# A change to a kernel

A Trainium2 kernel in raw Bass. Each change is traced through the code before it is run; then its result is given, and at the end why.

## The inputs

From the reference program:

~~~python
D_MODEL = 1024
BATCH = 1
SEQ = 256
DEPTH = 2
CHUNK = 64
N_BRANCH = 3
POOL_GROUPS = 4
POOL_GW = 128
POOL_W = POOL_GROUPS * POOL_GW
POOL_WINDOWS = (2, 4, 8, 16)
ML_HEADS = 4
ML_DH = 128
ML_W = ML_HEADS * ML_DH
CONV_W = 4
FOX_HEADS = 8
FOX_DH = 64
FOX_W = FOX_HEADS * FOX_DH
Q_BLOCK = 128
D_FF = 2816
N_EXPERTS = 8
TOP_K = 2
D_FF_EXPERT = 3584
MOE_BLOCK = 128
NORM_EPS = 1e-6
IN_SIZES = (POOL_W, ML_W, ML_W, ML_W, ML_W, ML_HEADS, ML_HEADS, FOX_W, FOX_W, FOX_W, FOX_HEADS, N_BRANCH * D_MODEL)
IN_W = sum(IN_SIZES)
N_DENSE = (DEPTH + 1) // 2
N_MOE = DEPTH // 2
DEPTH_2 = 1
HEAD_DIM = 64
RWKV_HEADS = 6
RWKV_W = RWKV_HEADS * HEAD_DIM
D_DECAY_LORA = 64
D_AAA_LORA = 64
D_GATE_LORA = 128
RWKV_SPLITS = (RWKV_W, RWKV_W, RWKV_W, D_DECAY_LORA, D_AAA_LORA, D_GATE_LORA)
RWKV_COLS = sum(RWKV_SPLITS)
GN_EPS = 64e-5
NSA_Q_HEADS = 6
NSA_KV_GROUPS = 2
NSA_Q_PER_KV = NSA_Q_HEADS // NSA_KV_GROUPS
NSA_W = NSA_Q_HEADS * HEAD_DIM
NSA_N_BRANCH = 3
CMP_LEN = 32
def setup_inputs(seed=0):
    out = dict(first_inputs(seed))
    for name, value in second_inputs(seed + 1).items():
        if name != "x":
            out[name + "_2"] = value
    return out
def setup_inputs(seed=0):
    import zlib
    import numpy as np
    out = dict(_drawn_inputs(seed))
    spreads = {}
    factors = {'ml_b_i': 64.0,
     'post_mix_norm_2': 3.577,
     'pre_ffn_norm_2': 3.566,
     'post_ffn_norm_2': 18.462,
     'rw_k_k_2': 27.071,
     'rw_k_a_2': 4.239,
     'rw_gn_w_2': 4.492,
     'rw_gn_b_2': 5.612,
     'cmp_pe_k_2': 64.0,
     'cmp_pe_v_2': 8.0,
     's5_lam_re_2': 64.0,
     's5_lam_im_2': 26.096,
     's5_log_dt_2': 27.136,
     's5_b_re_2': 37.088,
     's5_b_im_2': 36.808,
     's5_c_re_2': 35.6,
     's5_c_im_2': 36.2,
     'conv_b_2': 3.63,
     'ple_norm_2': 35.787}
    for name, (base, spread) in spreads.items():
        noise = np.random.default_rng([zlib.crc32(name.encode()), seed]).standard_normal(out[name].shape)
        drawn = base * np.exp(spread * noise) if base else spread * noise
        out[name] = __import__('jax').numpy.asarray(drawn.astype(out[name].dtype))
    for name, factor in factors.items():
        out[name] = (out[name] * factor).astype(out[name].dtype)
    return out
~~~

## The kernel

This version passes the check below. Parts that the changes do not touch are left out, as marked.

~~~python
from contextlib import ExitStack
import numpy as np
import concourse.bass as bass
from concourse import mybir
F32 = mybir.dt.float32
I32 = mybir.dt.int32
ALU = mybir.AluOpType
ACT = mybir.ActivationFunctionType
AX = mybir.AxisListType
P = 128
T = 256
TT = T // P
# ... lines 13 to 38 left out
        self.sem, self.n = sem, 0
    def on(self, ins, by=1):
        ins.then_inc(self.sem, by)
        self.n += by
        return ins
class Engine:
    def __init__(self, eng, own):
        self.e, self.own = eng, Signal(own)
# ... lines 47 to 52 left out
class Machine:
# ... lines 54 to 57 left out
        sem = lambda name: ctx.enter_context(nc.semaphore(name))
# ... lines 59 to 74 left out
        self.ring = self.sb("ring", [P, SLOTS, SLAB])
# ... lines 76 to 81 left out
    def signals(self, n):
        got = self.pools[self.turn][self.taken:self.taken + n]
        self.taken += n
        assert len(got) == n, "more semaphores than a pool has"
        return [Signal(s) for s in got]
    def sem(self):
        return self.signals(1)[0].sem
# ... lines 89 to 111 left out
        _, kt, n = self.plan[i]
# ... lines 113 to 226 left out
def param_source(a, name, at, n):
    if name in ("conv_w_2", "conv_b_2"):
        v = flat(a[name])
        return v[at * P:(at + n) * P].rearrange("(r p) -> r p", p=P)
    v = flat(a[name]) if at is None else flat(a[name][at])
    return v.rearrange("(r p) -> r p", p=P)
def setup(m):
# ... lines 234 to 251 left out
    m.at = {}
    with ExitStack() as ctx:
        xin = m.sb("xin", [P, TT, D], ctx=ctx)
        chain, consts, t_done = m.signals(3)
        n_tab = []
        for t, table in enumerate(PARAM_ROWS):
            r = 0
            for name, at, n in table:
                m.at[(name, at or 0)] = (t, r)
# ... lines 261 to 264 left out
            def _(sp):
                for t in range(TT):
                    sp.dma_start(xin[:, t, :], a["x"][0, t * P:(t + 1) * P, :]).then_inc(m.load_in[5 * t], 16)
                m.issue(sp, 2)
                m.ahead = 4
            @block.scalar
            def _(act):
                act.wait_ge(consts.sem, 1)
                m.table_rows = load_table(m, act, 0)
            @block.gpsimd
            def _(g):
                k = Engine(g, chain.sem)
                k.step(g.memset(ptab, 0.0), consts)
                k.step(g.memset(m.ident[:], 0.0))
                k.step(g.affine_select(out=m.ident[:], in_=m.ident[:], compare_op=ALU.not_equal, fill=1.0, base=0,
                                       pattern=[[-1, P]], channel_multiplier=1), consts)
                k.step(g.memset(m.ones[:], 1.0))
                k.step(g.memset(m.eps[:, 0:1], EPS))
                k.step(g.memset(m.eps[:, 1:2], GN_EPS))
                k.step(g.memset(m.quarter[:], 1.0 / 32))
                x = m.quarter[:].rearrange("p (j n) -> p j n", j=4)
                k.step(g.affine_select(out=x, in_=x, compare_op=ALU.is_ge, fill=0.0, base=0, pattern=[[-32, 4], [0, 64]],
                                       channel_multiplier=1))
                k.step(g.affine_select(out=x, in_=x, compare_op=ALU.is_ge, fill=0.0, base=31, pattern=[[32, 4], [0, 64]],
                                       channel_multiplier=-1))
            @block.tensor
            def _(pe):
                pe.wait_ge(consts.sem, 2)
                for t in range(TT):
                    pe.wait_ge(m.load_in[5 * t], 16)
                    for k in range(KD):
                        j = t * KD + k
                        ins = pe.transpose(m.bank[1 + j // 4][:, (j % 4) * P:(j % 4 + 1) * P],
                                           xin[:, t, k * P:(k + 1) * P], m.ident[:])
                        t_done.on(ins)
                pe.wait_ge(m.load_in[8], 16)
                t_done.on(pe.transpose(m.bank[0][:, 0:KD], ptab[0:KD, 0, :], m.ident[0:KD, 0:KD]))
            @block.vector
            def _(v):
                for j in range(4):
                    v.wait_ge(t_done.sem, 4 * (j + 1))
                    t, c = j // 2, (j % 2) * 4
                    v.tensor_copy(m.xT[:, c:c + 4, t * P:(t + 1) * P],
                                  m.bank[1 + j][:].rearrange("p (k n) -> p k n", k=4))
                v.wait_ge(t_done.sem, 17)
                v.tensor_copy(m.param[:, 0, 0:KD], m.bank[0][:, 0:KD])
        m.end_block()
def load_table(m, act, t):
    r = 0
    for name, at, k in PARAM_ROWS[t]:
        alone = t == 0 and r == 0
        act.dma_start(m.ptab[r:r + k, t, :], param_source(m.a, name, at, k)).then_inc(m.load_in[8 if alone else 1], 16)
# ... lines 317 to 328 left out
def turn_rest(m, block, ctx):
    counts = m.sb("counts", [P, 16], I32, ctx=ctx)
    turned, chain, fixed, counted = m.signals(4)
    @block.tensor
    def _(pe):
        pe.wait_ge(m.load_in[1], 16 * (m.table_rows + 1))
        for t in range(4):
            ins = pe.transpose(m.bank[5][:, t * P:(t + 1) * P], m.ptab[:, t, :], m.ident[:])
        ins.then_inc(turned.sem, 1)
    @block.scalar
    def _(act):
        act.wait_ge(turned.sem, 1)
        flat_ = m.param[:].rearrange("p t r -> p (t r)")
        act.activation(flat_[:, KD:], m.bank[5][:, KD:], ACT.Copy)
# ... lines 343 to 373 left out
    def _(v):
        k = Engine(v, counted.sem)
        v.wait_ge(fixed.sem, 1)
        k.step(v.tensor_copy(m.invcnt[:], counts[:]))
        k.step(v.reciprocal(m.invcnt[:], m.invcnt[:]))
        k.step(v.tensor_reduce(m.rowmod[:, 8:10], m.rowmod[:, 0:8].rearrange("p (a b) -> p b a", b=2), AX.X, ALU.add))
def par(m, name, at=0, j=0, n=1):
    t, r = m.at[(name, at)]
    return m.param[:, t, r + j:r + j + n]
def rmsnorm(m, src, dst, name, l=0, tmp=None, add_to=None, tiles=KD, width=D, extra=None):
    nc = m.nc
    with ExitStack() as ctx:
        sq = m.sb("norm_sq", [P, tiles, T], ctx=ctx)
        rstd, wide = m.sb("norm_rstd", [P, T // 4], ctx=ctx), m.sb("norm_wide", [P, T], ctx=ctx)
        sq_ready, sum_ready, root_ready, wide_ready, spread, vchain = m.signals(6)
        with nc.Block() as block:
            @block.scalar
            def _(act):
                act.activation(sq[:], src, ACT.Square).then_inc(sq_ready.sem, 1)
                act.wait_ge(sum_ready.sem, 1)
                act.activation(rstd[:], m.bank[7][:, 0:T // 4], ACT.Sqrt, scale=1.0 / width, bias=m.eps[:, 0:1]).then_inc(root_ready.sem, 1)
            @block.tensor
            def _(pe):
                pe.wait_ge(sq_ready.sem, 1)
                for k in range(tiles):
                    for j in range(4):
                        m.mm(pe, m.bank[7][32 * j:32 * j + 32, 0:T // 4], m.ones[:, 0:32], sq[:, k, 64 * j:64 * j + 64], k == 0,
                             k == tiles - 1, sum_ready if k == tiles - 1 and j == 3 else None)
                pe.wait_ge(wide_ready.sem, 1)
                pe.matmul(m.bank[6][:, 0:T], m.ones[:], wide[:], start=True, stop=True).then_inc(spread.sem, 1)
            @block.vector
            def _(v):
                k_ = Engine(v, vchain.sem)
                v.wait_ge(root_ready.sem, 1)
                k_.step(v.reciprocal(rstd[:], rstd[:]))
                k_.step(v.tensor_tensor(wide[:].rearrange("p (j n) -> p j n", j=4), m.quarter[:].rearrange("p (j n) -> p j n", j=4),
                                        rstd[:].rearrange("p (j n) -> p j n", j=1).broadcast_to([P, 4, T // 4]), ALU.mult), wide_ready)
                v.wait_ge(spread.sem, 1)
                for k in range(tiles):
                    to = dst[:, k, :] if add_to is None else sq[:, k, :]
                    ins = v.scalar_tensor_tensor(out=to, in0=src[:, k, :], scalar=par(m, name, l, k), in1=m.bank[6][:, 0:T],
                                                 op0=ALU.mult, op1=ALU.mult)
                    if add_to is not None:
                        k_.step(ins)
                        v.tensor_tensor(add_to[:, k, :], add_to[:, k, :], sq[:, k, :], ALU.add)
# ... lines 419 to 421 left out
            def _(sp):
                m.prefetch(sp)
        m.end_block()
def stay_awake(m, pe, bank, n):
    for _ in range(n):
# ... lines 427 to 438 left out
def projections(m, jobs, evacuate, vector_extra=None, extra=None):
    nc = m.nc
    pair_ready, pair_out = m.signals(2)
# ... lines 442 to 447 left out
        def _(pe):
            for i, (j, q, key, rhs, kt, outs, last) in enumerate(pairs):
                w = m.slab(pe, key) if isinstance(key, tuple) else key
                if i >= 4:
                    pe.wait_ge(pair_out.sem, i - 3)
                for h, (c, n) in enumerate(outs):
                    for k in range(kt):
                        end = h == len(outs) - 1 and k == kt - 1
                        m.mm(pe, m.bank[i % 4][0:n, h * T:(h + 1) * T], w[:, k, c:c + n], rhs[:, k, :],
                             k == 0, k == kt - 1, pair_ready if end else None)
                if last and isinstance(key, tuple):
                    m.done_with_slab()
            m.settle(pe, pair_ready)
        @block.vector
        def _(v):
            for i, (j, q, key, rhs, kt, outs, last) in enumerate(pairs):
                v.wait_ge(pair_ready.sem, i + 1)
                for h, (c, n) in enumerate(outs):
                    ins = evacuate(v, j, q + h, m.bank[i % 4][0:n, h * T:(h + 1) * T])
                pair_out.on(ins)
        @block.sync
        def _(sp):
            m.prefetch(sp)
# ... lines 471 to 473 left out
def first_projections(m, l, jobs, put, small_loads):
    nc = m.nc
    pairs = [(key, q, last) for key in jobs for q, last in ((0, False), (2, True))]
    with ExitStack() as ctx:
# ... lines 478 to 480 left out
        sq_ready, xg_ready, sum_ready, root_ready, wide_ready, spread, r_ready, pair_ready, pair_out, vchain = m.signals(10)
# ... lines 482 to 507 left out
            def _(act):
                for h in range(0 if l else 2):
                    act.activation(m.hT[:, 4 * h:4 * h + 4, :], m.xT[:, 4 * h:4 * h + 4, :], ACT.Square).then_inc(sq_ready.sem, 1)
                act.wait_ge(sum_ready.sem, 1)
                act.activation(rstd[:], m.bank[7][:, 0:T // 4], ACT.Sqrt, scale=1.0 / D, bias=m.eps[:, 0:1]).then_inc(root_ready.sem, 1)
                act.wait_ge(spread.sem, 1)
                act.activation(r[:], m.bank[6][:, 0:T], ACT.Copy).then_inc(r_ready.sem, 1)
# ... lines 515 to 537 left out
            def _(sp):
                m.prefetch(sp)
        m.end_block()
def token_major(m, jobs):
    nc = m.nc
    ready, out = m.signals(2)
    with nc.Block() as block:
        @block.tensor
        def _(pe):
            i = 0
            for key, dst, c0, n in jobs:
                w = m.slab(pe, key)
                for t in range(TT):
                    if i >= 4:
                        pe.wait_ge(out.sem, i - 3)
                    for k in range(KD):
                        m.mm(pe, m.bank[i % 4][:, 0:n], m.hT[:, k, t * P:(t + 1) * P], w[:, k, c0:c0 + n], k == 0,
                             k == KD - 1, ready if k == KD - 1 else None)
                    i += 1
                m.done_with_slab()
            m.settle(pe, ready)
        @block.vector
        def _(v):
            i = 0
            for key, dst, c0, n in jobs:
                for t in range(TT):
                    v.wait_ge(ready.sem, i + 1)
                    out.on(v.tensor_copy(dst[:, t, :], m.bank[i % 4][:, 0:n]))
                    i += 1
        @block.sync
        def _(sp):
            m.prefetch(sp)
# ... lines 570 to 572 left out
class Filler:
# ... lines 574 to 577 left out
    def start(self):
        self.made0, self.moved0 = self.made, self.moved
        self.ready, self.out = self.m.signals(2)
# ... lines 581 to 647 left out
                def _(act):
                    w = a["w_in"][l]
                    act.dma_start(wsm[:, :, 0:8], rows(w, C_MLI, 8)).then_inc(m.load_in[2], 16)
                    act.dma_start(wsm[:, :, 8:16], rows(w, C_FXF, 8)).then_inc(m.load_in[2], 16)
                    act.dma_start(wgrp[:], a["pool_w_grp"][l].rearrange("g c d -> c g d")).then_inc(m.load_in[2], 16)
                    act.wait_ge(m.load_in[2], 48 * (l + 1))
                    if l == 0:
                        load_rest(m, act)
# ... lines 656 to 674 left out
def local_mixers(m, l, u, cs, dT, wgrp, wsm, y_pool, raw, qk, mv, mo, fq, gi, gf, ff):
    nc = m.nc
    with ExitStack() as ctx:
# ... lines 678 to 680 left out
        vchain, achain, d_ready, pool_ready, conv_ready, exp_ready, ln_ready, one_in, plus_ready, mv_ready, mv_out, \
            pre_ready, pre_in, pair_ready = m.signals(14)
        half = lambda b, i: m.bank[b][:, i * T:(i + 1) * T]
        pairs = [("mlo", 0, 3), ("mlo", 1, 4), ("fxq", 0, 7), ("fxq", 1, 0)]
        with nc.Block() as block:
            @block.gpsimd
            def _(g):
                g.memset(one[:], 1.0).then_inc(one_in.sem, 1)
# ... lines 689 to 718 left out
            def _(act):
# ... lines 720 to 735 left out
                act.wait_ge(conv_ready.sem, 1)
# ... lines 737 to 742 left out
            def _(v):
# ... lines 744 to 766 left out
                def taps(first, last):
                    for tap in range(first, last):
# ... lines 769 to 776 left out
                        k.step(ins, conv_ready if tap == CONV_W - 1 else None)
# ... lines 778 to 796 left out
            def _(sp):
                m.prefetch(sp)
        m.end_block()
def mlstm(m, l, ctx, qk, mv, mo, gi, gf, y_ml, fill):
# ... lines 801 to 811 left out
    vchain, achain, stats, gt_ready, gt_out, bc_ready, e_ready, w_ready, qk_ready, p_ready, nd_ready, h_ready, sq_ready, \
        ms_ready, rs_ready, floor_ready, den_ready, head_out = m.signals(18)
# ... lines 814 to 926 left out
        def _(sp):
            m.prefetch(sp)
    m.end_block()
def attention(m, name, ctx, heads, put, fill=None, early=None):
    nc = m.nc
    n = len(heads)
    S = m.sb(f"S_{name}", [P, 2, 384], ctx=ctx)
# ... lines 934 to 937 left out
    sc_ready, vchain, s_ready, max_ready, x_ready, p_ready, pt_ready, pt_out, o_ready, o_out = m.signals(10)
# ... lines 939 to 1019 left out
            def _(g):
                early.weigh(g)
# ... lines 1022 to 1041 left out
        def _(sp):
            m.prefetch(sp)
# ... lines 1044 to 1059 left out
class Early:
    def __init__(self, m, gates, br, router=None):
        self.m, self.gates, self.br, self.router = m, gates, br, router
    def start(self):
        self.sig_ready, self.chain = self.m.signals(2)
# ... lines 1065 to 1072 left out
    def gated(self, eng, k, tiles):
        merged, ml = (x[:, tiles, :] for x in self.br)
        eng.wait_ge(self.sig_ready.sem, 1)
        k.step(eng.tensor_tensor(merged, merged, gate_of(self.gates, 0, 0)[:, tiles, :], ALU.mult))
        eng.wait_ge(self.sig_ready.sem, 2)
        k.step(eng.tensor_tensor(ml, ml, gate_of(self.gates, 0, 1)[:, tiles, :], ALU.mult))
        k.step(eng.tensor_tensor(merged, merged, ml, ALU.add))
def merge(m, l, ctx, y_fox, gates, br, router):
    merged, ml = br
    tmp = m.sb(f"gated_{l}", [P, 2, T], ctx=ctx)
    br_ready, sig_ready, br_out, ml_out, vchain, tile_done, pair_ready = m.signals(7)
    added, sq_done, xg_done, sums_ready, part_out, tok_ready, root_ready, turned = m.signals(8)
# ... lines 1085 to 1139 left out
        def _(act):
            for b in (1, 0, 2):
                act.activation(gate_of(gates, 1, b), gate_of(gates, 1, b), ACT.Sigmoid).then_inc(sig_ready.sem, 1)
            if router:
                act.activation(router.idle, m.eps[:, 0:1], ACT.Sqrt)
            squares = router.sq if router else m.hT
            for q in range(4):
                act.wait_ge(added.sem, q + 1)
                act.activation(squares[:, 2 * q:2 * q + 2, :], m.xT[:, 2 * q:2 * q + 2, :], ACT.Square).then_inc(sq_done.sem, 1)
            if router:
                act.wait_ge(tok_ready.sem, 1)
                act.activation(router.r, m.bank[1][:, 0:32].rearrange("p (t n) -> p t n", t=TT)[:, :, N_EXPERTS], ACT.Sqrt,
                               scale=1.0 / D, bias=m.eps[:, 0:1]).then_inc(root_ready.sem, 1)
        @block.gpsimd
        def _(g):
            g.wait_ge(sig_ready.sem, 1)
            g.tensor_tensor(ml[:, 4:8, :], ml[:, 4:8, :], gate_of(gates, 1, 1), ALU.mult).then_inc(ml_out.sem, 1)
# ... lines 1157 to 1194 left out
        def _(sp):
            if router:
                sp.dma_start(router.w[:, :, 0:N_EXPERTS], m.a["moe_w_router"][0].rearrange("(k p) e -> p k e", p=P))\
                    .then_inc(m.load_in[3], 16)
            m.prefetch(sp)
# ... lines 1200 to 1226 left out
class Weights:
    def __init__(self, w, t3, t2, t4):
        self.b = in_quarters(w)
        self.t3, self.t2, self.t4 = (shaped(x, self.b[0, 0]) for x in (t3, t2, t4))
    def of(self, p):
        b = self.b
        return {1: b[0, 0], 2: b[1, 0], 3: b[1, 1], 4: self.t4, 5: b[0, 1], 6: self.t2, 7: self.t3}[p]
    def make3(self, v):
        return v.tensor_tensor(self.t3, self.b[1, 1], self.b[0, 1], ALU.subtract)
    def make1(self, v):
        return v.tensor_tensor(self.b[0, 1], self.b[0, 1], self.b[0, 0], ALU.subtract)
    def make2(self, v):
        return v.tensor_tensor(self.t2, self.t3, self.b[0, 0], ALU.add)
    def make4(self, v):
        return v.tensor_tensor(self.t4, self.b[1, 0], self.t2, ALU.subtract)
FFN_GROUPS = tuple(min(512, D_FF - s) // P for s in range(0, D_FF, 512))
DOWN_ORDER = (0, 1, 2, 3, 5, 4)
PRODUCTS = (1, 5, 6, 2, 7, 3, 4)
FIRST_PRODUCTS = (1, 2, 5, 6, 7, 3, 4)
DOWN_PRODUCTS = (1, 6, 7, 4, 5, 3, 2)
def gated_ffn(m, name, norm, l, keys, conv=None, post=None, extra=None, spare=None):
    nc = m.nc
    groups = FFN_GROUPS
    NG, H = len(groups), KD // 2
# ... lines 1251 to 1263 stand in the diff
        rstd, wide, r = sb("rstd", T // 4), sb("wide", T), sb("r", T)
        act, S_h, S_d, p5 = sb("act", D_FF // P, T), sb("sums", 4, H, P), sb("act_sums", 4, 2, P), sb("p5", 4 * P)
        pieces = [m.ring[:, SLOTS - 1, i * 1024:(i + 1) * 1024] for i in range(4)]
        pieces += [m.ring[:, spare, i * 1024:(i + 1) * 1024] for i in range(2)] if spare is not None else \
            [sb("weight_sums_a", 1024), sb("weight_sums_b", 1024)]
        tbuf = [pieces[2 * i:2 * i + 2] for i in range(3)]
        C = [sb("c", 2, 4, T), xg.rearrange("p k n -> p (k n)").rearrange("p (a f n) -> p a f n", a=2, f=4)]
        to = m.ring[:, spare, 2048:4096].rearrange("p (a b n) -> p a b n", a=2, b=4) if conv else None
        S_raw = act[:, 14:22, :].rearrange("p k n -> p (k n)").rearrange("p (s k n) -> p s k n", s=4, k=H)
        raw, hid = Seven(xg, S_raw), Seven(m.hT[:], S_h)
        ads = [S_d, S_h.rearrange("p s k n -> p (s k n)")[:, 0:4 * 2 * P].rearrange("p (s k n) -> p s k n", s=4, k=2)]
        def down_tokens(j):
            f, n = 4 * DOWN_ORDER[j], groups[DOWN_ORDER[j]]
            return Seven(act[:, f:f + n, :], ads[j % 2][:, :, 0:n // 2, :])
        def pair(g):
            w = [m.slab_view(m.number[(keys[h], g * 512)]) for h in range(2)]
# ... lines 1280 to 1285 stand in the diff
        acc = {1: m.bank[6], 6: m.bank[7], 7: m.bank[0], 4: m.bank[1], 5: m.bank[3], 3: m.bank[4], 2: m.bank[5]}
        four = lambda b: b[:].rearrange("p (c n) -> p c n", c=4)
        quart = lambda x, c, t: x[:, 4 * c:4 * c + 4, t * P:(t + 1) * P]
        hq, xq = (lambda c, t: quart(m.hT, c, t)), (lambda c, t: quart(m.xT, c, t))
        def cq(g, c, t):
            n = groups[g] // 2
            return C[g % 2][:, :, c * n:(c + 1) * n, t * P:(t + 1) * P]
        def ps(g, p):
            n = groups[g] // 2
            return bank_of(g, p)[:, 0:2 * n * P].rearrange("p (a f n) -> p a f n", a=2, f=n)
        h_out, last_sq, last_sums, last_root, last_wide, last_spread, p_turned, p_in, embedded, u1_in, p5_used = m.signals(11)
        with nc.Block() as block:
            @block.tensor
            def _(pe):
                def product(g, p, halves=(0, 1)):
                    n, X, W = groups[g] // 2, hid if g else raw, pair(g)
                    for h in halves:
                        for f in range(n):
                            for k in range(H):
                                if post and g == 0 and p in (1, 2) and h == 0 and f == 0:
                                    pe.wait_ge(xg_ready.sem, k + 1 + (4 if p == 2 else 0))
                                c = (h * n + f) * P
                                m.mm(pe, bank_of(g, p)[:, c:c + P], W[h].of(p)[:, k, f * P:(f + 1) * P], X.tokens(p)[:, k, :],
                                     p in (1, 2, 5) and h == 0 and f == 0 and k == 0, k == H - 1,
                                     prod_done if h and f == n - 1 and k == H - 1 else None, skip_group_check=True)
                def down(j, p):
                    X, W = down_tokens(j), down_weights(j)
                    kt = groups[DOWN_ORDER[j]] // 2
                    for c in range(4):
                        for k in range(kt):
                            m.mm(pe, acc[p][:, c * P:(c + 1) * P], W.of(p)[:, k, c * P:(c + 1) * P], X.tokens(p)[:, k, :],
                                 j == 0 and c == 0 and k == 0, j == NG - 1 and k == kt - 1,
                                 prod_done if c == 3 and k == kt - 1 else None, skip_group_check=True)
                if post:
                    stay_awake(m, pe, 5, 2)
                    pe.wait_ge(wide_ready.sem, 1)
                    spread.on(pe.matmul(m.bank[6][:, 0:T], m.ones[:], wide, start=True, stop=True))
                    stay_awake(m, pe, 5, 4)
                for g in range(NG):
                    for h in range(2):
                        m.slab(pe, (keys[h], g * 512))
                    if g == 1:
                        pe.wait_ge(h_ready.sem, KD)
                    for p in order(g):
# ... lines 1330 to 1336 stand in the diff
                            pe.wait_ge(c_out.sem, g - 1)
                        if p == 2 and g >= 2:
                            pe.wait_ge(b_out.sem, g - 1)
                        if p == 3 or g == 0 and p == 7:
                            pe.wait_ge(p5_out.sem, g + 1)
                        if g == 0 and p == 7:
                            pe.wait_ge(s_ready.sem, Seven.S_NEEDED[3])
                            product(g, 3, (0,))
                        if p in (6, 7, 4):
                            pe.wait_ge(a_out.sem, 4 * g + (6, 7, 4).index(p) + 1)
                        product(g, p, (1,) if g == 0 and p == 3 else (0, 1))
                        if g == 0 and p == 1:
                            if post:
                                pe.wait_ge(sq_ready.sem, KD)
                            quarter_sums(m, pe, m.hT, KD, sum_ready)
                        if g == 0 and p == 5:
                            pe.wait_ge(wide_ready.sem, 2 if post else 1)
                            spread.on(pe.matmul(m.bank[6][:, 0:T], m.ones[:], wide, start=True, stop=True))
                    for h in range(2):
                        m.done_with_slab()
                    if post and g == 2:
                        pe.wait_ge(m.load_in[4], 16)
# ... lines 1359 to 1366 left out
                for j in range(NG):
                    m.slab(pe, (keys[2], DOWN_ORDER[j] * 512))
                    pe.wait_ge(act_ready.sem, acts[DOWN_ORDER[j]])
                    for p in DOWN_PRODUCTS:
                        if p in Seven.S_NEEDED:
                            pe.wait_ge(s_ready.sem, 8 + 4 * j + Seven.S_NEEDED[p])
                        if p in T_OF:
                            pe.wait_ge(t_ready.sem, td_at(j, T_OF[p]))
                        if j == 0 and p == 7:
                            pe.wait_ge(a_out.sem, 4 * (NG - 1))
                        if j == 0 and p == 4:
                            pe.wait_ge(b_out.sem, NG - 1)
                        if j == 0 and p == 5:
                            pe.wait_ge(a_out.sem, 4 * NG)
                        if j == 0 and p == 3:
                            pe.wait_ge(b_out.sem, NG)
                        if j == 0 and p == 2:
                            pe.wait_ge(c_out.sem, NG)
# ... lines 1385 to 1402 left out
                m.settle(pe, prod_done)
            @block.scalar
            def _(act_e):
                root = lambda n: act_e.activation(rstd, m.bank[7][:, 0:T // 4], ACT.Sqrt, scale=1.0 / D,
                                                  bias=m.eps[:, 0:1]).then_inc(root_ready.sem, 1)
                def copy_a(g, p, c, t):
                    act_e.wait_ge(prod_done.sem, at(g, p))
# ... lines 1410 to 1416 left out
                def copy_p5(g):
                    act_e.wait_ge(prod_done.sem, at(g, 5))
# ... lines 1419 to 1431 left out
                def first_tap(g, f):
# ... lines 1433 to 1439 left out
                    for h in range(2):
                        row = h * (D_FF // P) + n
                        ins = act_e.activation(to[:, h, n % 4, :], C[g % 2][:, h, f, :], ACT.Identity, scale=conv[0](2, row),
                                               bias=conv[1](row))
                    tap_ready.on(ins)
                def gelu(g, f):
# ... lines 1446 to 1448 left out
                    act_e.wait_ge(conv_ready.sem, n + 1)
# ... lines 1450 to 1465 left out
                for g in range(NG + 1):
                    short = g == NG - 1
                    if conv and g:
# ... lines 1469 to 1473 left out
                    if 1 <= g < NG:
                        copy_first(g)
                    if conv and g:
# ... lines 1477 to 1482 left out
                    if 1 <= g < NG:
                        copy_p5(g)
                    if conv and g:
# ... lines 1486 to 1490 left out
                    if g < NG:
                        copy_a(g, 6, 1, 0)
                    if conv and g:
# ... lines 1494 to 1498 left out
                    if g < NG:
                        copy_a(g, 7, 1, 1)
                    if conv and short:
                        first_tap(g - 1, 3)
                    if g < NG:
                        copy_a(g, 4, 0, 1)
                    if conv and short:
# ... lines 1506 to 1510 left out
                act_e.wait_ge(prod_done.sem, dn(NG - 1, 1))
                if post:
                    act_e.activation(hq(0, 0), four(acc[1]), ACT.Copy)
                u1_in.on(act_e.activation(hq(1, 0), four(acc[1]), ACT.Copy))
                if post:
                    act_e.activation(r[:, 0:1], m.eps[:, 0:1], ACT.Sqrt)
                for i, c in enumerate((4, 0)):
                    act_e.wait_ge(h_out.sem, i + 1)
                    if post:
                        last_sq.on(act_e.activation(xg[:, c:c + 4, :], m.hT[:, c:c + 4, :], ACT.Square))
                    else:
                        act_e.activation(m.hT[:, c:c + 4, :], m.xT[:, c:c + 4, :], ACT.Square)
                if post:
                    act_e.wait_ge(last_sums.sem, 1)
                    last_root.on(act_e.activation(rstd, m.bank[0][:, 0:T // 4], ACT.Sqrt, scale=1.0 / D, bias=m.eps[:, 0:1]))
            @block.vector
            def _(v):
                k = Engine(v, vchain.sem)
                def root(n):
                    v.wait_ge(root_ready.sem, n)
                    k.step(v.reciprocal(rstd, rstd))
                    k.step(widen(m, v, wide, rstd), wide_ready)
                def make31(g):
                    for h in range(2):
# ... lines 1535 to 1560 stand in the diff
                def down4(j):
                    if j < 2:
                        v.wait_ge(prod_done.sem, at(NG - 1, 4))
                    v.wait_ge(t_ready.sem, td_at(j, 2))
                    t_ready.on(down_weights(j).make4(v))
                def down_sums(j):
                    v.wait_ge(act_ready.sem, acts[DOWN_ORDER[j]])
                    if j >= 2:
                        v.wait_ge(prod_done.sem, dn(j - 2, 3))
                    elif j:
                        v.wait_ge(prod_done.sem, at(NG - 1, 4))
                    down_tokens(j).sum_tokens(v, k, s_ready)
                def add_c00(g):
                    v.wait_ge(prod_done.sem, at(g, 2))
                    v.wait_ge(a_out.sem, 4 * g + 1)
                    b_out.on(v.tensor_tensor(cq(g, 0, 0), cq(g, 0, 0), ps(g, 2), ALU.add))
                def add_c01(g):
                    v.wait_ge(prod_done.sem, at(g, 3))
                    v.wait_ge(a_out.sem, 4 * g + 2)
                    c_out.on(v.tensor_tensor(cq(g, 1, 0), cq(g, 1, 0), ps(g, 3), ALU.add))
                def add_c11(g):
                    v.wait_ge(a_out.sem, 4 * g + 3)
# ... lines 1583 to 1598 left out
                def taps(g, f):
                    n = 4 * g + f
                    v.wait_ge(tap_ready.sem, n + 1)
                    for j in (1, 0):
                        d = 2 - j
                        for h in range(2):
                            x = to[:, h, n % 4, :]
                            ins = v.scalar_tensor_tensor(out=x[:, d:], in0=C[g % 2][:, h, f, 0:T - d],
                                                         scalar=conv[0](j, h * (D_FF // P) + n), in1=x[:, d:],
                                                         op0=ALU.mult, op1=ALU.add)
                        k.step(ins, None if j else conv_ready)
                def gate_times(g, f):
                    n = 4 * g + f
                    v.wait_ge(sig_ready.sem, n + 1)
                    act_ready.on(v.tensor_tensor(act[:, n, :], to[:, 0, n % 4, :], to[:, 1, n % 4, :], ALU.mult))
                if post:
                    root(1)
                    v.wait_ge(spread.sem, 1)
                    for c in range(0, KD, 2):
                        two, x = C[0][:, 0, 0:2, :], m.xT[:, c:c + 2, :]
                        k.step(v.tensor_tensor(two, m.hT[:, c:c + 2, :], compact(m.bank[6][:, 0:T], 2), ALU.mult))
                        k.step(v.tensor_tensor(x, x, two, ALU.add), x_ready)
                make31(0)
                if post:
# ... lines 1623 to 1630 stand in the diff
                v.wait_ge(h_ready.sem, KD)
                hid.sum_tokens(v, k, s_ready)
                for g in range(NG):
                    if g == 1:
# ... lines 1635 to 1641 stand in the diff
                        for f in range(groups[g - 1]):
                            taps(g - 1, f)
                            if f:
                                gate_times(g - 1, f - 1)
# ... lines 1646 to 1659 stand in the diff
                    add_c11(g)
                if conv:
                    gate_times(NG - 2, 1)
                else:
                    times_up(NG - 1)
                down4(0)
                late = {1: ((NG - 2, 2),), 2: ((NG - 2, 3),), 3: ((NG - 1, 0), (NG - 1, 1))} if conv else {}
                for j in range(1, NG):
                    for g, f in late.get(j, ()):
                        taps(g, f)
                        gate_times(g, f)
                    down_sums(j)
                    down321(j)
                    down4(j)
                done = lambda p: v.wait_ge(prod_done.sem, dn(NG - 1, p))
                v.wait_ge(u1_in.sem, 1)
                if not post:
                    k.step(v.tensor_tensor(xq(0, 0), xq(0, 0), four(acc[1]), ALU.add))
                done(6)
                k.step(v.tensor_tensor(hq(1, 0), hq(1, 0), four(acc[6]), ALU.add))
                done(7)
                k.step(v.tensor_tensor(hq(1, 1), hq(1, 0), four(acc[7]), ALU.add))
                done(4)
                k.step(v.tensor_tensor(hq(0, 1), hq(1, 1), four(acc[4]), ALU.add))
                if not post:
                    v.tensor_tensor(xq(0, 1), xq(0, 1), hq(0, 1), ALU.add)
                done(5)
                v.tensor_tensor(hq(1, 1), hq(1, 1), four(acc[5]), ALU.add)
                k.step(v.tensor_tensor(hq(1, 0), hq(1, 0), four(acc[5]), ALU.add), p5_used)
                if not post:
                    v.tensor_tensor(xq(1, 1), xq(1, 1), hq(1, 1), ALU.add)
                done(3)
                ins = v.tensor_tensor(hq(1, 0), hq(1, 0), four(acc[3]), ALU.add)
                if not post:
                    k.step(ins)
                    ins = v.tensor_tensor(xq(1, 0), xq(1, 0), hq(1, 0), ALU.add)
                k.step(ins, h_out)
                for c in range(4, KD if not post else 4):
                    v.tensor_scalar(xg[:, c, :], m.xT[:, c, :], par(m, "mix_norm_g", 1, c), None, ALU.mult)
                done(2)
                to_ = hq if post else xq
                k.step(v.tensor_tensor(to_(0, 0), to_(0, 0), four(acc[2]), ALU.add), h_out)
                for c in range(0 if not post else 4, 4):
                    v.tensor_scalar(xg[:, c, :], m.xT[:, c, :], par(m, "mix_norm_g", 1, c), None, ALU.mult)
                if post:
# ... lines 1705 to 1710 stand in the diff
            def _(sp):
                m.prefetch(sp)
        m.end_block()
def dense_ffn(m):
    gated_ffn(m, "ffn", "ffn_norm_g", 0, ("ffg", "ffu", "ffd"))
def conv_ffn(m):
    m.ahead = 10 ** 6
    nf = D_FF // P
    def tap(j, row):
        r = j * 2 * nf + row
        return par(m, "conv_w_2", 0, r) if r < P else par(m, "conv_w_2", P, r - P)
    def bias(row):
        return par(m, "conv_b_2", 0, row) if row < nf else par(m, "conv_b_2", nf, row - nf)
    gated_ffn(m, "cffn", "pre_ffn_norm_2", 0, ("2g", "2u", "2d"), (tap, bias), post="post_mix_norm_2", extra=load_ple,
              spare=CONV_SPARE)
CAP = 96
GRP = CAP // 32
N_EXTRA = 2 * T // (CAP + 1)
N_STEPS = 1 + N_EXTRA * (D_FFE // P)
WAVES = ((0, 16), (16, 12))
LAST_BLOCK = D_FFE // P - 1
LAST = N_EXPERTS - 1
# ... lines 1733 to 1787 left out
class Prepared:
# ... lines 1789 to 1805 left out
    def start(self):
        self.masks_done, self.step_size, self.turn_in, self.sines, self.gchain, self.vchain = self.m.signals(6)
# ... lines 1808 to 1917 left out
class Routes:
# ... lines 1919 to 1925 left out
    def start(self):
        self.vchain, self.gchain, self.consts, self.mask_ready, self.pos_ready, self.e_ready, self.top_ready, self.h_out, \
            self.first_sel, self.diag_ready, self.rb_ready, self.rb_out = self.m.signals(12)
def experts(m, x, prep, router, rt):
# ... lines 1930 to 1933 left out
    gath, he_ready, g_ready, sg_ready, u_ready, mul_done, at_ready, d_done, ye_ready, sc_ready, added, sel_ready, selT_ready, \
        rows_ready, rows_out, sp_ready, sp_out, vchain = m.signals(18)
    w_in, some_ready, pair_ready, sig_ready, hid_ready, down_done, step_added, steps_ready = m.signals(8)
    index_ready, token_ready, pchain = m.signals(3)
    picked, brought = (Signal(x) for x in m.fetch)
    written, zero_ready, zero_in, pairs_ready, weighed = m.signals(5)
# ... lines 1940 to 1943 left out
    def count(eng):
        eng.wait_ge(steps_ready.sem, 1)
        return eng.value_load(x.steps[0:1, 3 * N_STEPS:3 * N_STEPS + 1], min_val=1, max_val=N_STEPS)
    half = GRP * 2
    with nc.Block() as block:
        @block.tensor
        def _(pe):
# ... lines 1951 to 1977 left out
            def contract(e, w):
                nb = waves(e)[w][1]
                for b in range(nb):
                    s = m.slab(pe, ("ed", e, w, b // 4))
                    for g in range(GRP):
                        for cg in range(4):
                            first, last = w == 0 and b == 0, w == 1 and b == nb - 1
                            end = last and g == GRP - 1 and cg == 3
                            m.mm(pe, DN[g // 2][32 * cg:32 * cg + 32, (g % 2) * T:(g % 2 + 1) * T], x.actT[w][:, g, b, :],
                                 s[:, b % 4, cg * T:(cg + 1) * T], first and g % 2 == 0, last, d_done if end else None,
# ... lines 1988 to 2369 left out
class Rota:
    def __init__(self, m, banks):
        self.m, self.banks, self.made, self.taken = m, banks, 0, 0
        self.ready, self.out = m.signals(2)
# ... lines 2374 to 2384 left out
class Second:
# ... lines 2386 to 2388 left out
    def __init__(self, m, ctx, prep):
# ... lines 2390 to 2407 left out
        self.at, n = {}, 0
        for key, k in self.ORDER:
            self.at[key] = n
            n += k
    def slot(self, s, at, *shape):
        n = int(np.prod(shape))
        assert at + n <= SLAB
        v = self.m.ring[:, s, at:at + n]
# ... lines 2416 to 2422 left out
    def project(self):
        m, at, slot = self.m, self.at, self.slot
# ... lines 2425 to 2439 left out
        with ExitStack() as ctx:
# ... lines 2441 to 2449 left out
            consts, blk_ready, h_ready, hid_in, hid_turned, hid_ready, kc_ready, kc_out, s_ready, s_in, x_ready, p_ready, o_ready = m.signals(13)
            shifted, kk0, sq_ready, lora, cum_ready, exps, vchain, gchain, achain = m.signals(9)
            xg_ready, xg1_ready, squared, sum_ready, root_ready, rsum_ready, spread, h_done, bc_turned, bc_out = m.signals(10)
            moved = lambda eng, key, n: eng.wait_ge(rota.out.sem, at[key] + n)
# ... lines 2454 to 2787 left out
                def _(sp):
                    a = m.a
                    for i, x in enumerate("kv"):
                        sp.dma_start(self.w1[i], a[f"cmp_w1_{x}_2"][0].rearrange("(m p) h -> p m h", p=P)).then_inc(m.load_in[8], 16)
                        sp.dma_start(self.cw2[i], a[f"cmp_w2_{x}_2"][0]).then_inc(m.load_in[8], 16)
                    sp.dma_start(self.w2[0:64, :], a["rw_w2_2"][0]).then_inc(m.load_in[8], 16)
                    sp.dma_start(self.w2[64:128, :], a["rw_a2_2"][0]).then_inc(m.load_in[8], 16)
                    sp.dma_start(self.g2, a["rw_g2_2"][0]).then_inc(m.load_in[8], 16)
                    m.prefetch(sp)
            m.end_block()
    def attend(self):
# ... lines 2799 to 2815 left out
        with ExitStack() as ctx:
# ... lines 2817 to 2820 left out
            mat_ready, mat_out, turned, turned_out, lm_ready, x_in, p_ready, pp_out, dx_ready, dxt_ready, x_out, xt_out, \
                sc_ready, s_ready, max_ready, e_ready, sm_ready, pt_ready, pt_out, o_ready, o_out, vchain, gchain, late_ready, late_out, late_in, angled, summed = m.signals(28)
            b12 = lambda b: m.bank[b][:, 0:384].rearrange("p (a n) -> p a n", a=6)
            first = lambda x, w: x.rearrange("p a n -> p (a n)").rearrange("p (b u w) -> p b u w", u=2, w=w)[:, :, 0, :]
# ... lines 2825 to 2828 left out
            with m.nc.Block() as block:
# ... lines 2830 to 2958 left out
                def _(v):
# ... lines 2960 to 2997 left out
                    for n in range(1, LEVELS + 2):
# ... lines 2999 to 3001 left out
                        if n < LEVELS:
                            v.wait_ge(dx_ready.sem, n)
                            for c in range(2):
                                xs = first(X[R2[c]], w)
# ... lines 3006 to 3030 left out
                def _(act):
# ... lines 3032 to 3055 left out
                    for n in range(1, LEVELS + 2):
                        a, b, w = 2 * (n - 1), 2 * (n - 1) + 1, 2 ** n
                        if n <= LEVELS:
                            act.wait_ge(p_ready.sem, n)
                            for c in range(2):
                                pp_out.on(act.activation(first(PP[R2[c]], w), out_of(4 + c, R2[c], w), ACT.Copy))
# ... lines 3062 to 3114 left out
                def _(sp):
                    m.prefetch(sp)
            m.end_block()
    def scan(self):
# ... lines 3119 to 3133 left out
        with ExitStack() as ctx:
            S = m.sb("sec_state", [P, 3, HD], ctx=ctx)
            Sn = m.sb("sec_state_new", [P, 3, HD], ctx=ctx)
            kv_ready, kv_out, state_ready, r_ready, r_out, u_ready, u_out, ds_ready, o_ready, o_in, mean_ready, d_ready, \
                sq_ready, var_ready, root, r_done, mix_done, out_ready, past_ready = m.signals(19)
            bu_ready, bu_used, sin, sums, z_ready, pa, pb, y_ready, y_in, gelu, glu_ready, sg_ready, vchain = m.signals(13)
            osq_ready, osum_ready, copied, normed, affine = m.signals(5)
# ... lines 3141 to 3431 left out
                def _(sp):
                    sp.dma_start(self.wglu, m.a["s5_w_glu_2"][0].rearrange("(k p) n -> p k n", p=P)).then_inc(m.load_in[3], 16)
                    m.ahead = m.number[("2g", 0)] + 2
                    m.prefetch(sp)
# ... lines 3436 to 3454 left out
    def _(sp):
        sp.dma_start(m.ple_in[:], m.a["p_2"][0, 0].rearrange("(t p) d -> p t d", p=P)).then_inc(m.load_in[4], 16)
def last_norms(m):
    nc, a = m.nc, m.a
    ORDER = (0, 2, 1, 3, 4, 6, 5, 7)
    with ExitStack() as ctx:
# ... lines 3461 to 3463 left out
        e_ready, e_out, sq_ready, sum_ready, root_ready, wide_ready, spread, x_ready, gate_ready, sig_ready, \
            e_done, out_ready, turned, copied, stored, vchain, achain = m.signals(17)
# ... lines 3466 to 3507 left out
            def _(act):
                for i in range(4):
                    if i >= 2:
                        act.wait_ge(e_ready.sem, i - 1)
                    act.activation(e[:, 2 * i:2 * i + 2, :], m.bank[2 + i][:].rearrange("p (a n) -> p a n", a=2), ACT.Copy)\
                        .then_inc(e_out.sem, 1)
                act.wait_ge(e_out.sem, 4)
                act.activation(g[:], e[:], ACT.Square).then_inc(sq_ready.sem, 1)
                act.wait_ge(sum_ready.sem, 1)
                act.activation(r2[:], m.bank[7][:, T // 4:T // 2], ACT.Sqrt, scale=1.0 / D, bias=m.eps[:, 0:1]).then_inc(root_ready.sem, 1)
                for i, n in enumerate(ORDER):
                    act.wait_ge(gate_ready.sem, i + 1)
                    act.activation(g[:, n, :], m.bank[n // 2][:, n % 2 * T:(n % 2 + 1) * T], ACT.Sigmoid).then_inc(sig_ready.sem, 1)
                act.wait_ge(turned.sem, KD)
                act.activation(y[:, 1, 512:1024], m.bank[7][:], ACT.Copy).then_inc(copied.sem, 1)
# ... lines 3523 to 3551 left out
            def _(sp):
                m.clear_last(sp)
                out = a["out"][0].rearrange("(t p) d -> p t d", p=P)
                sp.wait_ge(copied.sem, 2)
                for t in range(TT):
                    sp.dma_start(out[:, t, 0:512], y[:, t, 0:512]).then_inc(m.load_in[4], 16)
                sp.wait_ge(stored.sem, 1)
                sp.dma_start(out[:, 0, 512:1024], y[:, 0, 512:1024]).then_inc(m.load_in[4], 16)
                sp.wait_ge(copied.sem, 3)
                sp.dma_start(out[:, 1, 512:1024], y[:, 1, 512:1024]).then_inc(m.load_in[4], 16)
                sp.wait_ge(m.load_in[4], 16 * 5)
# ... lines 3563 to 3598 left out
~~~

## The check

Each version is built for the chip and then run in the instruction-level simulator with its race detector on. The run must end, and the outputs must be finite and agree with the reference within bounds. A version can fail by a data race, a semaphore race, a deadlock, NaN or inf, wrong values, a read of memory that it has not written, or a refusal by the build. The simulator fills memory that was never written with NaN and refuses most reads of bytes that still belong to an earlier tile.

## Change 1, to the kernel above

~~~diff
--- before.py
+++ after.py
@@ -1251,13 +1251,14 @@
     order = lambda g: PRODUCTS if g else FIRST_PRODUCTS
     at = lambda g, p: 7 * g + order(g).index(p) + 1
     dn = lambda j, p: 7 * NG + 7 * j + DOWN_PRODUCTS.index(p) + 1
-    t_at = lambda g, t: 8 * g + {3: 2, 1: 4, 2: 6, 4: 8}[t]
-    td_at = lambda j, t: 8 * NG + 4 * j + {3: 1, 2: 2, 1: 3, 4: 4}[t]
+    t_at = (lambda g, t: 4 * g + {3: 2, 1: 4, 2: 2, 4: 4}[t]) if conv else (lambda g, t: 8 * g + {3: 2, 1: 4, 2: 6, 4: 8}[t])
+    td_at = lambda j, t: (4 if conv else 8) * NG + 4 * j + {3: 1, 2: 2, 1: 3, 4: 4}[t]
     T_OF = {5: 1, 6: 2, 7: 3, 4: 4}
     acts = [sum(groups[:g + 1]) if conv else g + 1 for g in range(NG)]
     prod_done, t_ready, s_ready, a_out, p5_out, b_out, c_out, c11_in, sig_ready, act_ready, y_ready, vchain, achain = m.signals(13)
     sq_ready, xg_ready, x_ready, sum_ready, root_ready, wide_ready, spread, r_ready, scaled, h_ready = m.signals(10)
-    tap_ready, conv_ready = m.signals(2)
+    tap_ready, conv_ready, t24_ready = m.signals(3)
+    t_sig = {t: t24_ready if conv and t in (2, 4) else t_ready for t in (1, 2, 3, 4)}
     with ExitStack() as ctx:
         sb = lambda n, *shape: m.sb(f"{name}_{n}", [P, *shape], ctx=ctx)[:]
         xg = sb("xg", KD, T) if post else m.kept[:]
@@ -1280,6 +1281,13 @@
             return [Weights(w[h], tbuf[g % 2][h], tbuf[(g + 1) % 2][h], tbuf[2][h]) for h in range(2)]
         def down_weights(j):
             return Weights(m.slab_view(m.number[(keys[2], DOWN_ORDER[j] * 512)]), *(tbuf[i][j % 2] for i in range(3)))
+        def for_both(eng, g, t):
+            if g:
+                eng.wait_ge(prod_done.sem, at(g - 1, 7 if t == 2 else 4))
+            first = 3 if t == 2 else 2
+            eng.wait_ge(t_sig[first].sem, t_at(g, first))
+            for w in pair(g):
+                t_sig[t].on(w.make2(eng) if t == 2 else w.make4(eng))
         def arrived(eng, key):
             m.slab(eng, key)
         bank_of = lambda g, p: m.bank[3 * (g % 2) + {1: 0, 6: 0, 7: 0, 4: 0, 2: 1, 5: 2, 3: 2}[p]]
@@ -1330,7 +1338,7 @@
                         if p in Seven.S_NEEDED:
                             pe.wait_ge(s_ready.sem, (4 if g else 0) + Seven.S_NEEDED[p])
                         if p in T_OF:
-                            pe.wait_ge(t_ready.sem, t_at(g, T_OF[p]))
+                            pe.wait_ge(t_sig[T_OF[p]].sem, t_at(g, T_OF[p]))
                         if p == 1 and g >= 2:
                             pe.wait_ge(a_out.sem, 4 * (g - 1))
                         if p == 5 and g >= 2:
@@ -1535,26 +1543,20 @@
                         arrived(v, (keys[h], g * 512))
                         if g and h == 0:
                             v.wait_ge(prod_done.sem, at(g - 1, 6))
-                            v.wait_ge(t_ready.sem, t_at(g - 1, 4))
+                            v.wait_ge(t_sig[4].sem, t_at(g - 1, 4))
                         t_ready.on(pair(g)[h].make3(v))
                     for h in range(2):
                         v.wait_ge(t_ready.sem, t_at(g, 3) - 1 + h)
                         t_ready.on(pair(g)[h].make1(v))
                 def make2(g):
-                    if g:
-                        v.wait_ge(prod_done.sem, at(g - 1, 7))
-                    v.wait_ge(t_ready.sem, t_at(g, 3))
-                    for h in range(2):
-                        t_ready.on(pair(g)[h].make2(v))
+                    for_both(v, g, 2)
                 def make4(g):
-                    if g:
-                        v.wait_ge(prod_done.sem, at(g - 1, 4))
-                    v.wait_ge(t_ready.sem, t_at(g, 2))
-                    for h in range(2):
-                        t_ready.on(pair(g)[h].make4(v))
+                    for_both(v, g, 4)
                 def down321(j):
                     arrived(v, (keys[2], DOWN_ORDER[j] * 512))
                     v.wait_ge(prod_done.sem, dn(j - 2, 4) if j >= 2 else at(NG - 1, 7))
+                    if j < 2:
+                        v.wait_ge(t_sig[4].sem, t_at(NG - 1, 4))
                     k.step(down_weights(j).make3(v), t_ready)
                     t_ready.on(down_weights(j).make2(v))
                     t_ready.on(down_weights(j).make1(v))
@@ -1623,8 +1625,9 @@
                     v.wait_ge(xg_ready.sem, KD)
                 raw.sum_tokens(v, k, s_ready)
                 root(2 if post else 1)
-                make2(0)
-                make4(0)
+                if not conv:
+                    make2(0)
+                    make4(0)
                 v.wait_ge(r_ready.sem, 1)
                 for c in range(KD):
                     v.tensor_tensor(m.hT[:, c, :], xg[:, c, :], r, ALU.mult).then_inc(h_ready.sem, 1)
@@ -1635,7 +1638,6 @@
                         scale_first()
                     if g == NG - 1 and conv:
                         taps(g - 1, 0)
-                        make4(g)
                         gate_times(g - 1, 0)
                         taps(g - 1, 1)
                     elif g and conv:
@@ -1646,14 +1648,14 @@
                         gate_times(g - 1, groups[g - 1] - 1)
                     elif g:
                         times_up(g - 1)
-                    if g and not (g == NG - 1 and conv):
+                    if g and not conv:
                         make4(g)
                     if g + 1 < NG:
                         make31(g + 1)
                     add_c00(g)
-                    if g + 1 < NG:
+                    if g + 1 < NG and not conv:
                         make2(g + 1)
-                    else:
+                    if g + 1 == NG:
                         down_sums(0)
                         down321(0)
                     add_c01(g)
@@ -1705,6 +1707,12 @@
                     v.wait_ge(last_root.sem, 1)
                     k.step(v.reciprocal(rstd, rstd))
                     last_wide.on(widen(m, v, wide, rstd))
+            if conv:
+                @block.gpsimd
+                def _(gp):
+                    for g in range(NG):
+                        for_both(gp, g, 2)
+                        for_both(gp, g, 4)
             if extra:
                 extra(m, block)
             @block.sync
~~~

### Trace

1. The diff, hunk by hunk.
- Head: for `conv`, `t_at` becomes 4 per group (3→2, 1→4 on `t_ready`; 2→2, 4→4 on the new `t24_ready`). `td_at` starts at 4·NG. One more semaphore is taken.
- `for_both`: the bodies of make2 and make4, for either engine.
- PE: the T wait goes through `t_sig`.
- `make31`, `make2`, `make4`, `down321`: waits renamed, and a new wait in `down321` for j < 2.
- Prologue and group loop: VectorE no longer runs make2/make4 when `conv`.
- A new GpSimd function loops over g and runs both.

2. Counts with `conv`. `FFN_GROUPS` is (4,4,4,4,4,2), so NG = 6. VectorE's `make31(g)` adds two for make3 and two for make1. For g=0, `t_ready` reaches 2 then 4; for g=3, 14 then 16; for g=5, 22 then 24. These are `t_at(g,3)=4g+2` and `t_at(g,1)=4g+4`. GpSimd adds two for make2 and two for make4, so `t24_ready` reaches 4g+2 and 4g+4, ending at 24. In the down phase each j adds make3, make2, make1 and make4: j=0 gives 25, 26, 27, 28, matching `td_at` with base 24. For j=1, `down321` precedes `down4`, and `down4(0)` precedes both, so 29 to 32 match. Each of the two semaphores has one incrementing engine, so no threshold can be met by a different increment.

3. Counts without `conv`. `t_sig` maps everything to `t_ready`, and the old 8-per-group formula stays. The order on VectorE remains make31, make2, make4 for each group. The added wait in `down321(0)` asks for `t_at(5,4)=48`. At g=5, `if g and not conv: make4(g)` runs earlier in the same trip, so 48 is reached by instructions already ahead on that queue. The split `if g + 1 == NG` still fires only at g=5.

4. Does GpSimd read weights before they land? make2 reads `b[0,0]` and t3; make4 reads `b[1,0]` and t2. GpSimd has no `arrived` call. Its first wait is `t_sig[3].sem, t_at(g,3)`, which is 4g+2, met only after both make3 calls. Each make3 follows `arrived(v, (keys[h], g*512))`. Both slabs are therefore present, and both t3 halves are complete. make1 writes `b[0,1]` concurrently, which neither make2 nor make4 touches.

5. Buffer reuse. t3(g) is `tbuf[g%2]`, t2(g) is `tbuf[(g+1)%2]`, t4 is `tbuf[2]`.
- make2(1) writes `tbuf[0]`, which is t3(0). Product 7 of g=0 reads it; the wait `at(0,7)` covers that. make2(0) read it too, and GpSimd waited for `t24_ready` 2 before make4(0).
- make3(1) on VectorE writes `tbuf[1]`, which is t2(0). Product 6 is covered by `at(0,6)`, and make4(0)'s read by the wait for `t24_ready` 4.
- make4(1) overwrites t4 after `at(0,4)`.
- Middle trip g=3: t3 is `tbuf[1]`, t2 is `tbuf[0]`; make2(3) waits for `at(2,7)`, make3(3) for `at(2,6)` and `t24_ready` 12. The pairing holds.

6. Hand-off to the down phase. For g=5, t3 is `tbuf[1]` and t2 is `tbuf[0]`. `down321(0)` writes `tbuf[0][0]` and `tbuf[1][0]`; j=1 writes the other halves. PE reads end by `at(5,7)`, since PRODUCTS puts 6 before 7. GpSimd's make4(5) still reads t2 at that point, and the added `v.wait_ge(t_sig[4].sem, 24)` closes it. `down4(0)` and `down4(1)` write `tbuf[2]` after `at(5,4)`, which itself follows make4(5).

7. Could a slab be refilled while GpSimd reads it? PE calls `done_with_slab()` after all seven products. The last one in both orders is 4, and its wait is now `t24_ready` ≥ 4g+4. Both GpSimd reads are complete before product 4, so a release following PE covers them. The body of the release is left out, but nothing in it needs to know GpSimd.

8. Is there a cycle? GpSimd at g needs VectorE's make3(g), PE's 7(g-1) and then 4(g-1). VectorE's `make31(g+1)` needs PE 6(g) and make4(g). make4(g) needs PE 4(g-1), which needs make4(g-1). By induction from g=0, whose GpSimd work needs only `t_ready` 2, every edge points to an earlier group or product. For g=5, `down321(0)` waits for make4(5), whose needs are 4(4) and make2(5), neither behind `down321`. PE's last-group products do not need the down weights.

9. Does removing VectorE's waits expose something else? The removed waits were `at(g-1,7)`, `at(g-1,4)` and its own `t_ready`. `add_c00(g)`, `add_c01(g)` and `add_c11(g)` wait for their own products or copies. `hT` is written after `r_ready`, which follows the root and spread that follow the PE sums. `down_sums(0)` writes `S_d`, separate from `S_h`; `down_sums(1)` has its own `at(5,4)`.

10. Is the engine legal? The operands are ring views and `weight_sums`-style pieces, all SBUF; `conv` uses a spare slot, bytes 0 to 2047 of its columns, apart from `to` at 2048. The Trainium skill on the GPSIMD engine says it supports elementwise tensor_tensor, only slower, and cannot touch PSUM. It also warns that consecutive Pool instructions are no barrier between cores. Each core here works on its own partitions, and the make2-to-make4 dependency has a semaphore wait as well.

11. Semaphore budget. `gated_ffn` now takes 13+10+3+11 = 37. `scan` takes 19+13+5 = 37 visibly in one `with`, so a pool of that size is evidenced. The allocation lines are left out.

12. Does `extra` collide with the new GpSimd function? `load_ple` has its decorator left out; its argument is named `sp`, as in every sync function, while GpSimd functions use other names, such as `g`. If its DMA were queued behind the GpSimd loop, PE's `pe.wait_ge(m.load_in[4], 16)` after g=2 would stall make4(5)'s chain. The printed naming points to the sync queue, where nothing precedes it that depends on this.

13. Weighing. No printed access is left unordered, and no count disagrees. The riskiest new access is make4(5)'s read of t2 against `down321(0)`'s write to `tbuf[0][0]`; it is closed by the wait on `t_sig[4].sem` at 24. The remaining doubts are the hidden decorator and the pool size. The forecast is that the version passes.

Verdict before the run: it passes the check (chance of passing: 85 in 100).

### Result

The version passed the check. It also gave the right result on a Trainium2 chip.

## Why change 1 passed

A near version failed with a data race:

~~~text
RaceCondition: Single-core race (core 0)
WRITE(ring) without proper synchronization with prior op READ(ring) which is Pool instruction #265, but this WRITE is only synchronized with Pool instructions through #264.
Prior Instruction I-18357 :  PL TensorTensor wait:S[phase0_25]>=22 out=[dt.float32@ring_set+4096:[[28672, 128], [1, 512]]] in=[dt.float32@ring_set+9216:[[28672, 128], [256, 4], [1, 128]], dt.float32@ring_set+24576:[[28672, 128], [1, 512]]] op=AluOpType.subtract  update:S[phase0_25]++1
[cut]
~~~

From that version to this one:

~~~diff
--- before.py
+++ after.py
@@ -1556,4 +1556,6 @@
                     arrived(v, (keys[2], DOWN_ORDER[j] * 512))
                     v.wait_ge(prod_done.sem, dn(j - 2, 4) if j >= 2 else at(NG - 1, 7))
+                    if j < 2:
+                        v.wait_ge(t_sig[4].sem, t_at(NG - 1, 4))
                     k.step(down_weights(j).make3(v), t_ready)
                     t_ready.on(down_weights(j).make2(v))
~~~

The easiest place to break is the hand-off to the down phase. `for_both(gp, g, 4)` moves the last make4 to another engine, while `down321(0)` on VectorE reuses its scratch buffer. For g=5, t2 is `tbuf[0]`, and down make3 with j=0 writes `tbuf[0][0]`.

The existing wait, `at(NG - 1, 7)`, covers the PE reads of t2 and t3. PE product 6 waited for `t24_ready` 22, so this also covers make2(5), but not make4(5).

The near version lacked only `v.wait_ge(t_sig[4].sem, t_at(NG - 1, 4))`. Its message fits: a Pool `subtract` waiting for 22 = `t_at(5,2)` is make4(5), and the input at `ring_set+24576` with 512 elements is its t2. The WRITE was ordered only through Pool #264, likely make2(5)'s second half. The WRITE is cut off; it is likely down make3(0).

The added lines wait for 24, after both halves of make4(5). The message states the deciding rule: a write must be synchronized with the prior read on the other engine. Earlier groups have the same protection in `make31`, through `t_sig[4].sem`.

The trace in hindsight. Step 6 decided it: it named make4(5)'s read of t2 against `down321(0)` and the wait at 24, the pair the near version's message fits. These three wordings are false, none of which changes the outcome. Step 4 calls the `t_sig[3].sem` wait GpSimd's first; for g > 0 `for_both` waits on `prod_done` before it. Step 10 says "bytes 0 to 2047"; the slices of the spare slot count float32 elements, not bytes. Step 8 says the g=0 GpSimd work "needs only `t_ready` 2". make4(0) also waits for `t24_ready` 2, from make2(0) ahead of it on the same queue, so no cycle arises. Recounted, 22, 24, 25 to 32, 48 and 37 semaphores hold. Step 7 rested on the left-out release body, step 9 partly on left-out waits, step 11 on the unprinted pool size and step 12 on a guess from the name `sp`. The pass settles the pool size and that no stall or race arose there in the checked run.

To carry over. When a producer step moves from VectorE to GpSimd, check each VectorE write that reuses its input buffer, including in the next phase: a wait on a PE product covers only the GpSimd work that this product, or one ahead of it on the PE queue, waited for, directly or through another engine.
